# A change to a kernel

A Trainium2 kernel in raw Bass. Each change is traced through the code before it is run; then its result is given, and at the end why.

## The inputs

From the reference program:

~~~python
D_MODEL = 1024
BATCH = 1
SEQ = 512
DEPTH = 1
N_HEADS = 16
HEAD_DIM = 64
N_KV = 4
GROUP = N_HEADS // N_KV
ROPE_DIM = HEAD_DIM // 4
ROPE_THETA = 500000.0
CMP_BLOCK = 32
CMP_STRIDE = 16
CMP_HIDDEN = 4 * HEAD_DIM
SEL_BLOCK = 64
SEL_TOPK = 16
WINDOW = 512
Q_BLOCK = 128
CONV_DIM = D_MODEL
CONV_WIDTH = 31
D_FF = ((8 * D_MODEL // 3 + 255) // 256) * 256
EPS = 1e-6
SPLIT_SIZES = [N_HEADS * HEAD_DIM] + [N_KV * HEAD_DIM] * 6 + [3 * N_HEADS, CONV_DIM, CONV_DIM, D_MODEL, D_MODEL]
IN_COLS = sum(SPLIT_SIZES)
_first_inputs = first_inputs
_narrow_inputs = first_inputs
POOL_WINDOWS = (2, 4, 8, 16)
N_POOL_GROUPS = 4
POOL_WIDTH = D_MODEL // 2
POOL_GROUP = POOL_WIDTH // N_POOL_GROUPS
POOL_OUT_GROUP = D_MODEL // N_POOL_GROUPS
DN_HEADS = 8
DN_HEAD_DIM = 128
DN_WIDTH = DN_HEADS * DN_HEAD_DIM
CONV_K = 4
CHUNK = 64
D_FF_2 = 4 * D_MODEL
PLE_DIM = 256
LN_EPS = 1e-5
RMS_EPS = 1e-6
L2_EPS = 1e-6
DEEPNORM_ALPHA = (2.0 * DEPTH) ** 0.25
QKV_WIDTH = 3 * DN_WIDTH
def setup_inputs(seed=0):
    out = dict(first_inputs(seed))
    for name, value in second_inputs(seed + 1).items():
        if name != "x":
            out[name + "_2"] = value
    for name, value in third_inputs(seed + 2).items():
        if name != "x":
            out[name + "_3"] = value
    return out
def setup_inputs(seed=0):
    import zlib
    import numpy as np
    out = dict(_drawn_inputs(seed))
    spreads = {}
    factors = {'g_mix_3': 2.69, 'g_pe_3': 19.821, 'sinks_3': 4.763, 'rel_bias_3': 4.497}
    for name, (base, spread) in spreads.items():
        noise = np.random.default_rng([zlib.crc32(name.encode()), seed]).standard_normal(out[name].shape)
        drawn = base * np.exp(spread * noise) if base else spread * noise
        out[name] = __import__('jax').numpy.asarray(drawn.astype(out[name].dtype))
    for name, factor in factors.items():
        out[name] = (out[name] * factor).astype(out[name].dtype)
    return out
~~~

## The kernel

This version passes the check below. Parts that the changes do not touch are left out, as marked.

~~~python
import math
from contextlib import ExitStack
import numpy as np
import concourse.bass as bass
from concourse import mybir
F32 = mybir.dt.float32
F32R = mybir.dt.float32r
I32 = mybir.dt.int32
ALU = mybir.AluOpType
ACT = mybir.ActivationFunctionType
AX = mybir.AxisListType
P = 128
# ... lines 13 to 15 left out
TT = S // P
NH, DH, NKV = 16, 64, 4
GROUP = NH // NKV
# ... lines 19 to 100 left out
def build(nc, t, out, blocks=(1, 2, 3)):
    ctx = ExitStack()
    FIRST, COUNT, LAST, n_units = plan(blocks)
    with ctx:
# ... lines 105 to 465 left out
        def _(a):
# ... lines 467 to 667 left out
            def block_1():
# ... lines 669 to 747 left out
                token_major("token_major", 5, lambda k: [(V_TOK[:, k], slice(0, P))],
                            lambda k: ACT.Sigmoid if k == 4 else ACT.Copy,
                            lambda k: [query_high(n) for n in ((), (), (7, 6), (5, 4), (3, 2))[k]], whole=True)
                tables(SILU)
                def hidden_by_position(m):
                    a.activation(HID_T[:, m], bank[6 + m][0:124, 0:256], ACT.Silu).then_inc(hidden_ready, 1)
                def hidden_turned(m):
                    a.copy(HID[:, m].rearrange("p c n -> p (c n)"), bank[2 + m][:, 0:248]).then_inc(hidden_ready, 1)
                FC = FIRST["compress"]
                for k in range(1, 4):
                    pass_hi(FC + k, (FC + k) % 2)
                query_high(1)
                query_high(0)
                a.wait_ge(cmp_sum, 1)
                hidden_by_position(0)
                a.wait_ge(cmp_sum, 2)
                hidden_turned(0)
                a.wait_ge(pads_zero, 3)
                a.wait_ge(cmp_sum, 3)
                a.copy(KC_R[:, 0, :, 0:NCMP], bank[6][:, 0:124].rearrange("p (g n) -> p g n", g=NKV)).then_inc(kc_hi_made, 1)
                a.wait_ge(mm_done, FC + 4)
                hidden_by_position(1)
                split_hi(FC + 4, FC % 2)
                a.wait_ge(cmp_sum, 4)
                hidden_turned(1)
                tables(LOG_EXP)
                a.wait_ge(cmp_sum, 5)
                for q in range(TT):
                    ins = a.copy(VC_T[q * NC2:q * NC2 + NCMP, q], bank[7][0:NCMP, 0:NKV * DH])
                ins.then_inc(cmp_ready, 1)
                FA = FIRST["attn_gate"]
                a.wait_ge(blocks_made, 4)
                def keep_gate(p, at):
                    a.wait_ge(mm_done, FA + p + 1)
                    a.copy(GA[:, p], at).then_inc(act_read, 1)
                for p in range(2):
                    split_hi(FA + p + 1, (FA + p + 1) % 2)
                    keys_high(p, 0)
                    keys_high(p, 1)
                    keep_gate(p, bank[(FA + p) % 2])
                c.add("read", 8)
                def silus(first, end, base):
                    tables(SILU)
                    for k in range(first, end):
                        a.wait_ge(centered, base + KT + k + 1)
                        if k >= 2:
                            a.wait_ge(lo_made, 2 * KT + k - 1)
                        a.activation(tmp[:, k % 2], Z_OUT[:, k], ACT.Silu, bias=col(1, "conv_nb", k),
                                     scale=col(1, "conv_ng", k)).then_inc(full_made, 1)
                def exps(n):
                    b, kw = n % 2, (head_and_tile(n)[1] + 1) * P
                    a.wait_ge(neg_ready, n + 1)
                    if n >= 3:
                        a.wait_ge(tr_done, n - 2)
                    for j in range(2):
                        a.activation(by_tile(probabilities(n, j)[:, 0:kw]), score_branches(n)[:, j], ACT.Exp, bias=MX[:, b, j:j + 1],
                                     accum_out=SUMS[:, n % 4, j:j + 1]).then_inc(exp_done, 1)
                def scale_rows(n):
                    kw = (head_and_tile(n)[1] + 1) * P
                    a.wait_ge(factor_ready, n + 1)
                    a.wait_ge(exp_done, 2 * n + 2)
                    for j in range(2):
                        rows = probabilities(n, j)[:, 0:kw]
                        a.activation(rows, rows, ACT.Copy, scale=FACTOR[:, n % 2, j:j + 1]).then_inc(p_scaled, 1)
                def keep_pt(n):
                    h, qt = head_and_tile(n)
                    a.wait_ge(tr_done, n + 1)
                    if n >= 2:
                        a.wait_ge(pv_done, n // 2)
                    kw = (qt + 1) * P
                    a.copy(PT[:, n % 2, 0, 0:kw], bank[0][:, 0:kw]).then_inc(pt_kept, 1)
                    if qt == 0:
                        a.copy(PCT[:, h % 2], bank[0][:, P:2 * P]).then_inc(c_kept, 1)
                def compressed_exp(h):
                    a.wait_ge(c_shifted, h + 1)
                    a.activation(PC[:, h % 2, :, 0:NCMP], PC[:, h % 2, :, 0:NCMP], ACT.Exp).then_inc(c_exp, 1)
                compressed_exp(0)
                compressed_exp(1)
                exps(0)
                N = NH * TT
# ... lines 828 to 841 stand in the diff
                        split_hi(FA + 3 + n // 8, (FA + 3 + n // 8) % 2)
                a.wait_ge(lo_made, 2 * KT)
                base = c["centered"]
                split_hi(FIRST["conv_merge_gate"] + 1, (FIRST["conv_merge_gate"] + 1) % 2)
                for k in range(8):
                    U = FIRST["conv_merge_gate"] + k
                    a.wait_ge(mm_done, U + 1)
                    if k < 7:
                        split_hi(U + 2, U % 2)
                    a.activation(CONV_GATE[:, k], bank[U % 2][:], ACT.Sigmoid).then_inc(act_read, 1)
                    if k < 2:
                        for j in range(4 * k, 4 * k + 4):
                            a.activation(GA[:, j], GA[:, j], ACT.Sigmoid).then_inc(gates_open, 1)
                    if 1 <= k <= 3:
                        for j in ((0, 1), (2, 3, 4), (5, 6, 7))[k - 1]:
                            a.wait_ge(centered, base + j + 1)
                            square(tmp[:, j % 2], Z_OUT[:, j])
                    if k == 4:
                        rstd()
                    if k == 5:
                        silus(0, 4, base)
                    if k == 7:
                        silus(4, 8, base)
                c.add("centered", 2 * KT)
                c.add("read", 8)
                def residual_back(i, u, U, s):
                    if u == 1:
                        a.wait_ge(merged, 2 * i + 1)
                        a.dma_start(X[:, bass.ds(2 * i, 1), :], t["x"][:, bass.ds(2 * i, 1), :]).then_inc(x_back, 16)
                loop("conv_out", residual_back)
                a.dma_start(RING[:, 0:2], t["p2"]).then_inc(p_in, 16)
                a.wait_ge(merged, 8)
                a.dma_start(X[:, 1:KT:2], t["x"][:, 1:KT:2]).then_inc(x_back, 16)
                c.add("dve_read", 8)
                stage_with_operand("attn_out", 1, "g_ffn", B)
                load_consts(2)
                for q in range(3):
                    gated(f"ffn_up_{q}", ACT.Silu, q == 0, True)
                    if q < 2:
                        loop(f"ffn_down_{q}")
                        c.add("dve_read", 8)
                stage_with_shifted_sums("ffn_down_2")
            def put_aside(name, n, j, to):
                a.wait_ge(proj_done, 3 * n + j + 1) if j < 3 else a.wait_ge(mm_done, FIRST[name] + 1)
                a.copy(to, bank[2 + j][:]).then_inc(proj_kept, 1)
                c.add("proj_kept")
            def send_aside(src, to, read, sent):
                a.wait_ge(proj_read, read)
                a.wait_ge(proj_kept, c["proj_kept"])
                a.wait_ge(set_aside, sent) if sent else None
                a.dma_start(to, src).then_inc(set_aside, 16)
            def block_2():
                U = FIRST["proj_2"] + 1
                split_hi(U, U % 2)
                shifted_rstd()
                put_aside("proj_2", 0, 2, RING[:, 2])
                put_aside("proj_2", 0, 3, RING[:, 3])
                send_aside(RING, proj_rows[0, :, 0:4], 2, 0)
                def next_weights(k):
                    if k in (0, 3):
                        V = U + 1 + k // 3
                        split_hi(V, V % 2)
                norm_out(lambda k: edge_col("ln_in_g", k), lambda k: edge_col("ln_in_b", k), A, between=next_weights)
                a.wait_ge(set_aside, 16)
                a.wait_ge(mm_done, U + 1)
                for j in range(4):
                    a.copy(RING[:, j], bank[2 + j][:]).then_inc(proj_kept, 1)
                c.add("proj_kept", 4)
                send_aside(RING, proj_rows[0, :, 4:8], 2, 16)
                load_cols(2)
                def keep(dst):
                    def epilogue(i, u, U, s):
                        a.wait_ge(mm_done, U + 1)
                        a.copy(dst[:, bass.ds(2 * i + u, 1), :].rearrange("p a t -> p (a t)"), bank[s][:]).then_inc(act_read, 1)
                    return epilogue
                loop("pool_in", keep(U_POOL[:, :, 16:]), True)
                token_major("beta_a", 1, lambda k: [(BA, slice(0, 16))])
                for U in (FIRST["qkv"] + 1, FIRST["qkv"] + 2):
                    split_hi(U, U % 2)
                    if U == FIRST["qkv"] + 1:
# ... lines 922 to 1240 left out
        def _(v):
# ... lines 1242 to 1458 left out
            def block_1():
# ... lines 1460 to 1571 left out
                    with_rope = j >= 2 and QK_ORDER[j - 2] < 14
                    if with_rope:
                        rope(ROPED.index(QK_ORDER[j - 2]))
                    if 10 <= j < 14:
                        blocks_with_positions((j - 10) // 2, j % 2)
                    conv_taps(taken, taken + BESIDE[j], in_psum)
                    taken += BESIDE[j]
                rope(12)
                conv_taps(taken, taken + 6, in_psum)
                taken += 6
                rope(13)
                v.tensor_copy(K_RAW, QK[:, 8:12]).then_inc(raw_kept, 1)
                v.tensor_copy(Q_RAW, QK[:, 0]).then_inc(raw_kept, 1)
                v.wait_ge(raw_kept, 2)
                conv_taps(taken, taken + 3, in_psum)
                taken += 3
                for i in range(8):
                    v.wait_ge(q_hi_made, i + 1)
                    for h in (14 - 2 * i, 15 - 2 * i):
                        hi, lo, raw_q = query_parts(h)
                        ins = v.tensor_tensor(lo, raw_q, hi.bitcast(F32), ALU.subtract)
                    ins.then_inc(q_lo_made, 1)
                    n = -(-(EARLY - taken) // (8 - i))
                    conv_taps(taken, taken + n, in_psum)
                    taken += n
                for dst, name, width in ((IDENT_R, "ident", P), (CAUSAL_R, "causal", P), (CAUSAL_2R[:, P:], "causal", P),
                                         (CMP_MASK_R.rearrange("p (q n) -> p q n", q=TT)[:, :, 0:NCMP], "cmp_mask", TT * NCMP)):
                    src = const(1, name, width)
                    v.tensor_copy(dst, src if width == P else src.rearrange("p (q n) -> p q n", q=TT)).then_inc(masks_made, 1)
                v.wait_ge(kc_hi_made, 1)
                v.tensor_tensor(KC_R[:, 1, :, 0:NCMP], bank[6][:, 0:124].rearrange("p (g n) -> p g n", g=NKV),
                                KC_R[:, 0, :, 0:NCMP].bitcast(F32), ALU.subtract).then_inc(cmp_ready, 1)
                def keys_low(g, j):
                    own = key_half(g, 0, j, g % 2).bitcast(F32)
                    v.wait_ge(k_hi_made, 4 * g + 2 * j + 2)
                    for half in range(2):
                        v.tensor_tensor(key_half(g, 1, j, half), key_raw(g, j), own, ALU.subtract).then_inc(k_lo_made, 1)
                for g in range(2):
                    for j in range(2):
                        keys_low(g, j)
                gates_before = c["act_read"] + 8 + 16 + 5
                reads = gates_before + 8
                def maxima(n):
                    b = n % 2
                    v.wait_ge(qk_done, n + 1)
                    v.tensor_reduce(MX[:, b], score_branches(n), AX.XY, ALU.max, negate=True).then_inc(neg_ready, 1)
                def row_factor(n):
                    h, qt = head_and_tile(n)
                    v.wait_ge(exp_done, 2 * n + 2)
                    link(v.reciprocal(FACTOR[:, n % 2], SUMS[:, n % 4, :]))
                    v.tensor_tensor(FACTOR[:, n % 2], FACTOR[:, n % 2], V_TOK[:, 4, qt, NH + h:h + 2 * NH + 1:NH],
                                    ALU.mult).then_inc(factor_ready, 1)
                def keep_second_pt(n):
                    kw = (head_and_tile(n)[1] + 1) * P
                    v.wait_ge(tr_done, n + 1)
                    if n >= 2:
                        v.wait_ge(pv_done, n // 2)
                    v.tensor_copy(PT[:, n % 2, 1, 0:kw], bank[6][:, 0:kw]).then_inc(pt_kept, 1)
                def per_row(x):
                    return x.unsqueeze(2).to_broadcast([P, TT, NCMP])
                def compressed_shift(h):
                    v.wait_ge(c_scores, h + 1)
                    at = h % 2 * TT * NC2
                    sc = bank[5][:, at:at + TT * NC2].rearrange("p (q n) -> p q n", q=TT)[:, :, 0:NCMP]
                    link(v.tensor_reduce(CST, sc, AX.X, ALU.max))
                    if h >= 2:
                        v.wait_ge(tr_done, (h // 2 - 1) * 8 + h % 2 + 1)
                    v.tensor_tensor(PC[:, h % 2, :, 0:NCMP], sc, per_row(CST), ALU.subtract).then_inc(c_shifted, 1)
                def compressed_sum(h):
                    to, rows = CMP_FACTOR[:, h % 2], PC[:, h % 2, :, 0:NCMP]
                    v.wait_ge(c_exp, h + 1)
                    link(v.tensor_reduce(to, rows, AX.X, ALU.add))
                    link(v.reciprocal(to, to))
                    link(v.tensor_tensor(to, to, V_TOK[:, 4, :, h:h + 1].rearrange("p q a -> p (q a)"), ALU.mult))
                    v.tensor_tensor(rows, rows, per_row(to), ALU.mult).then_inc(c_scaled, 1)
                def keep_heads(hp):
                    v.wait_ge(pv_done, 4 * hp + 4)
                    v.tensor_copy(TURNED[:, hp], bank[7]).then_inc(o_read, 1)
                N = NH * TT
                v.wait_ge(pads_zero, 3)
# ... lines 1652 to 1674 stand in the diff
                        keep_heads((n - 10) // 8)
                v.wait_ge(o_read, 8)
                v.wait_ge(conv_done, KT)
                for k in range(KT):
                    add_chunk(Z_OUT, k)
                center(Z_OUT)
                variance()
                for k in range(KT):
                    v.tensor_tensor(Z_OUT[:, k], Z_OUT[:, k], stat[:, 1], ALU.mult).then_inc(centered, 1)
                split(KT, lambda k, to: None, B)
                v.wait_ge(act_read, reads + 8)
                v.wait_ge(gates_open, 8)
                first, made, used = FIRST["conv_out"], c["made"], c["dve_read"]
                with v.Fori(0, 4) as i:
                    for u in range(2):
                        n = 2 * i + u
                        z = Z[:, bass.ds(n, 1), TAPS - 1:].rearrange("p a t -> p (a t)")
                        hi = HI[A][:, bass.ds(n, 1), :].rearrange("p a t -> p (a t)")
                        lo = LO[A][:, bass.ds(n, 1), :].rearrange("p a t -> p (a t)")
                        g = GA[:, bass.ds(n, 1), :].rearrange("p a t -> p (a t)")
                        v.tensor_tensor(g, g, TURNED[:, bass.ds(n, 1), :].rearrange("p a t -> p (a t)"), ALU.mult).then_inc(attn_gated, 1)
                        v.wait_ge(mm_done, first + n + 1)
                        v.scalar_tensor_tensor(z, bank[(first + u) % 2][:], col(1, "b_conv_out", n),
                                               CONV_GATE[:, bass.ds(n, 1), :].rearrange("p a t -> p (a t)"),
                                               ALU.add, ALU.mult).then_inc(dve_read, 1)
                        v.wait_ge(dve_read, used + n + 1)
                        v.wait_ge(attn_gated, n + 1)
                        v.tensor_tensor(z, z, g, ALU.add).then_inc(merged, 1)
                        v.wait_ge(merged, n + 1)
                        v.tensor_copy(hi, z).then_inc(hi_made, 1)
                        v.wait_ge(hi_made, made + n + 1)
                        v.tensor_tensor(lo, z, hi.bitcast(F32), ALU.subtract).then_inc(lo_made, 1)
                c["act_read"] = reads + 8
                c.add("made", 8)
                c.add("dve_read", 8)
                v.wait_ge(x_back, 16 * 5)
                residual_add_operand("attn_out", 1, "g_ffn", B)
                variance()
                for q in range(3):
                    scaled_operands(f"ffn_up_{q}", A)
                    (residual_add if q < 2 else residual_add_final)(f"ffn_down_{q}")
                    if q == 0:
                        v.wait_ge(p_in, 32)
                        for k in range(2):
                            to_operand(RING[:, k], E2, k)
            def to_operand(src, dst, k):
                v.tensor_copy(HI[dst][:, k], src).then_inc(hi_made, 1)
                v.wait_ge(hi_made, c.add("made"))
                v.tensor_tensor(LO[dst][:, k], src, HI[dst][:, k].bitcast(F32), ALU.subtract).then_inc(lo_made, 1)
            def squared_relu(name, dst, scaled=False):
                first, made, used = FIRST[name], c["made"], c["dve_read"]
                v.wait_ge(mm_done, first)
                v.wait_ge(lo_made, made)
                with v.Fori(0, 4) as i:
                    for u in range(2):
                        n = 2 * i + u
                        v.wait_ge(mm_done, first + n + 1)
                        if made + u >= 2:
                            v.wait_ge(lo_made, made + n - 1)
                        o, y = bank[(first + u) % 2][:], tmp[:, u]
                        if scaled:
                            v.scalar_tensor_tensor(tmp[:, 2 + u], o, 0.0, stat[:, 1], ALU.max, ALU.mult).then_inc(dve_read, 1)
                            v.wait_ge(dve_read, used + n + 1)
                            v.tensor_tensor(y, tmp[:, 2 + u], tmp[:, 2 + u], ALU.mult).then_inc(relu_made, 1)
                            v.wait_ge(relu_made, c["relu"] + n + 1)
                        else:
                            v.tensor_scalar(tmp[:, 2 + u], o, 0.0, None, ALU.max).then_inc(relu_made, 1)
                            v.wait_ge(relu_made, c["relu"] + n + 1)
                            v.tensor_tensor(y, o, tmp[:, 2 + u], ALU.mult).then_inc(dve_read, 1)
                            v.wait_ge(dve_read, used + n + 1)
                        hi = HI[dst][:, bass.ds(n, 1), :].rearrange("p a t -> p (a t)")
                        lo = LO[dst][:, bass.ds(n, 1), :].rearrange("p a t -> p (a t)")
                        v.tensor_copy(hi, y).then_inc(hi_made, 1)
                        v.wait_ge(hi_made, made + n + 1)
                        v.tensor_tensor(lo, y, hi.bitcast(F32), ALU.subtract).then_inc(lo_made, 1)
                c.add("relu", 8)
                c.add("made", 8)
                c.add("dve_read", 8)
            def put_aside(n, to):
                for j in range(2):
# ... lines 1755 to 2185 left out
        def _(pe):
# ... lines 2187 to 2338 left out
            def block_1():
# ... lines 2340 to 2397 left out
                        ins = pe.matmul(bank[7][0:NCMP, g * DH:(g + 1) * DH], HID[:, 1, mt, g * NCMP:(g + 1) * NCMP], CW2V[:, mt],
                                        start=mt == 0, stop=mt == 1)
                ins.then_inc(cmp_sum, 1)
                FA = FIRST["attn_gate"]
                banks_free()
                for p in range(2):
                    unit(FA + p, (FA + p) % 2, A)
                pe.wait_ge(cmp_ready, 2)
                def scores(n):
                    h, qt = head_and_tile(n)
                    g, q = h // GROUP, QUERIES[:, h, qt * P:qt * P + P]
                    n_cols = 2 * (qt + 1) * P
                    if n % (4 * GROUP) == 0:
                        pe.wait_ge(k_lo_made, 4 * g + 4)
                    if n >= 2:
                        pe.wait_ge(exp_done, 2 * n - 2)
                    if n % 8 == 5 and h + 1 < NH:
                        pe.wait_ge(c_shifted, h + 3)
                    o = score_tile(n)
                    for a in range(0, n_cols, S):
                        e = min(a + S, n_cols)
                        pe.matmul(o[:, a:e], q, KEYS[:, g, 0, a:e], start=True, stop=False)
                        pe.matmul(o[:, a:e], q, KEYS[:, g, 1, a:e], start=False, stop=e < n_cols)
                    pe.matmul(o[:, n_cols - 2 * P:], IDENT_R, CAUSAL_2R, start=False, stop=True).then_inc(qk_done, 1)
                def compressed_scores(h):
                    g = h // GROUP
                    if h:
                        pe.wait_ge(c_shifted, h)
                    at = h % 2 * TT * NC2
                    pe.matmul(bank[5][:, at:at + TT * NC2], IDENT_R, CMP_MASK_R, start=True, stop=False, skip_group_check=True)
                    for qt in range(TT):
                        for x in range(2):
                            ins = pe.matmul(bank[5][:, at + qt * NC2:at + (qt + 1) * NC2], QUERIES[:, h, qt * P:qt * P + P], KC_R[:, x, g],
                                            start=False, stop=qt == TT - 1 and x == 1, skip_group_check=True)
                    ins.then_inc(c_scores, 1)
                def gate_filler(i):
                    U, k = FA + 2 + i // KT, i % KT
                    if k == 0:
                        pe.wait_ge(w_lo_ready, U + 1)
                        pe.wait_ge(act_read, c["act_read"] + 2 + i // KT)
                    ins = three(bank[1], w_hi[:, U % 2, k], w_lo[:, U % 2, k], HI[A][:, k], LO[A][:, k], k == 0, k == KT - 1)
                    if k == KT - 1:
                        ins.then_inc(mm_done, 1)
                def transposes(n):
                    h, qt = head_and_tile(n)
                    pe.wait_ge(p_scaled, 2 * n + 2)
                    if n >= 1:
                        pe.wait_ge(pt_kept, 2 * n)
                    if n % 8 in (1, 2):
                        pe.wait_ge(c_kept, n // 8 * 2 + n % 8)
                    if qt == 0:
                        pe.wait_ge(c_scaled, h + 1)
                        pe.transpose(bank[0][:, P:2 * P], PC_ROWS[:, h % 2], ident)
                    for j in range(2):
                        for k in range(qt + 1):
                            ins = pe.transpose(bank[6 * j][:, k * P:k * P + P], probabilities(n, j)[:, k * P:k * P + P], ident)
                    ins.then_inc(tr_done, 1)
                def values(n):
                    h, qt = head_and_tile(n)
                    g = h // GROUP
                    pe.wait_ge(pt_kept, 2 * n + 4)
                    pe.wait_ge(c_kept, h + 2)
                    if qt == 0 and h:
                        pe.wait_ge(o_read, h // 2)
                    def both_heads(v_rows, p_cols, start, stop):
                        for x in range(2):
                            ins = pe.matmul(bank[7][x * DH:x * DH + DH, qt * P:qt * P + P], v_rows, p_cols(x), start=start, stop=stop,
                                            tile_position=(0, x * DH), skip_group_check=True)
                        return ins
                    for j in range(2):
                        for k in range(qt + 1):
                            both_heads(V_TOK[:, 2 * j + g // 2, k, (g % 2) * DH:(g % 2) * DH + DH],
                                       lambda x: PT[:, x, j, k * P:k * P + P], j == 0 and k == 0, False)
                    both_heads(VC_T[:, qt, g * DH:(g + 1) * DH], lambda x: PCT[:, x], False, True).then_inc(pv_done, 1)
                pe.wait_ge(act_read, c["act_read"] + 2)
                pe.wait_ge(tok_kept, 5)
                pe.wait_ge(masks_made, 4)
                pe.wait_ge(q_lo_made, 8)
                pe.wait_ge(conv_done, KT * 3 // 4)
                N = NH * TT
# ... lines 2478 to 2492 stand in the diff
                for k in range(KT):
                    U = FIRST["conv_merge_gate"] + k
                    if k:
                        pe.wait_ge(act_read, c["act_read"] + k - 1)
                    unit(U, U % 2, A)
                    if k == 1:
                        pe.wait_ge(o_read, 8)
                        mean()
                    if k == 4:
                        sum_squares()
                c.add("act_read", KT)
                last["reader"] = "act_read"
                single("conv_out", dve_read, B, fresh=True)
                single("attn_out", dve_read, A, fresh=True)
                for q in range(3):
                    scaled_pairs(f"ffn_up_{q}", B, q == 0)
                    single(f"ffn_down_{q}", dve_read, A, COUNT[f"ffn_up_{q}"] // 2, fresh=True,
                           pivot=pivot(pivot_ready, 1, tmp[:, 3]) if q == 2 else None)
                    if q == 0:
                        c.add("made", 2)
            def next_block(b):
                if b == blocks[0]:
                    pe.wait_ge(params_in, 32)
                else:
                    pe.wait_ge(consts_in, 16 * blocks.index(b))
            def made(n):
                pe.wait_ge(lo_made, c.add("made", n))
            def projection(name, n, dst, wait_for=lambda j: None):
                U = FIRST[name] + n
                s = U % 2
                pe.wait_ge(w_lo_ready, U + 1)
                for j in range(KT):
                    if n == 0 and j == 4:
                        mean()
                    if n == 0 and j == 5:
                        sum_squares()
                    if j % 2 == 0:
                        wait_for(j // 2)
                    ins = three(bank[2 + j // 2][:], w_hi[:, s, j], w_lo[:, s, j], HI[dst][:, j % 2], LO[dst][:, j % 2], j % 2 == 0, j % 2 == 1)
                    if j % 2 and j < KT - 1:
                        ins.then_inc(proj_done, 1)
                ins.then_inc(mm_done, 1)
            def embed_2():
                abase = c["act_read"]
                banks_free(True)
                for n in range(KT):
                    U = FIRST["ple_2"] + n
                    if n == 1:
                        other_bank_free()
                    pe.wait_ge(act_read, abase + max(n - 1, 0))
                    unit(U, U % 2, A, made=c["made"] if n == 0 else None,
                         before_last=pivot(x_added, 1, X[:, 0]) if n == 1 else None)
                c.add("made", KT)
                c.add("act_read", 8)
                c.add("dve_read", 8)
            def embed_3():
                gbase = c["gate_scaled"]
                banks_free(True)
                for n in range(KT):
                    U = FIRST["ple_3"] + n
                    if n == 1:
                        other_bank_free()
                    if n >= 2:
                        pe.wait_ge(gate_scaled, gbase + n - 1)
                    unit(U, U % 2, B, made=c["made"] if n == 0 else None, before_last=sum_squares if n == 0 else None)
                squares = c["sq_added"]
                pe.wait_ge(sq_added, squares + KT - 3)
                for half, total in zip(HALVES, sum_bank):
                    pe.matmul(total[:, half], ones, stat[:, 1, half], start=True, stop=False)
                pe.wait_ge(sq_ready, KT * (squares // (KT - 1)) + KT - 1)
                for half, total in zip(HALVES, sum_bank):
                    pe.matmul(total[:, half], ones, tmp[:, 0, half], start=False, stop=False)
                for i, (half, total) in enumerate(zip(HALVES, sum_bank)):
                    pe.wait_ge(sq_added, squares + KT - 3 + i + 1)
                    pe.matmul(total[:, half], ones, tmp[:, 1, half], start=False, stop=True).then_inc(sq_summed, 1)
                c.add("made", KT)
                c.add("act_read", 8)
                c.add("dve_read", 8)
                c.add("gate_scaled", 8)
            def block_2():
# ... lines 2573 to 2754 left out
            def block_3():
# ... lines 2756 to 2783 left out
                def scores(m):
                    h, st = m // 4, 3 - m % 4
                    o = bank[2 + m % 3][:, 0:S - P * st]
                    if m >= 3:
                        pe.wait_ge(a_ready, m - 2)
                    pe.matmul(o, sb_keys(h)[:, st * P:st * P + P], QA[:, h // 2, st * P:],
                              start=True, stop=False, skip_group_check=True)
                    pe.matmul(o[:, 0:P], IDENT_R, CAUSAL_R, start=False, stop=False, skip_group_check=True).then_inc(z_ready, 1)
# ... lines 2792 to 2851 left out
                for i in range(34):
                    if i < 32:
                        scores(i)
# ... lines 2855 to 2890 left out
def units(w):
    K, N = w.shape
    n = -(-N // P)
    u = np.zeros((n, P, KT, P), np.float32)
    w = np.pad(w, ((0, 0), (0, n * P - N)))
# ... lines 2896 to 2903 left out
def stream_1(z):
    w = z["w_in"]
    edges = np.cumsum([0] + [NH * DH] + [NKV * DH] * 6 + [3 * NH] + [D] * 4)
# ... lines 2907 to 2992 left out
~~~

## The check

Each version is built for the chip and then run in the instruction-level simulator with its race detector on. The run must end, and the outputs must be finite and agree with the reference within bounds. A version can fail by a data race, a semaphore race, a deadlock, NaN or inf, wrong values, a read of memory that it has not written, or a refusal by the build. The simulator fills memory that was never written with NaN and refuses most reads of bytes that still belong to an earlier tile. The race detector takes semaphore waits and drains, with what follows from them, as order. Queue order serves between TensorE's matmuls and transposes, except in the row-tile case below; on another engine it does not order a compute instruction's write after an earlier compute instruction's read, whatever the distance. It also counts as data races, when nothing orders them, two engines on one PSUM bank and 32-partition quadrant, reads included; two matmuls from different row tiles of one tiling mode into one bank and quadrant; and two Pool instructions in which different Q7 cores both read or both write the same 16 partitions, the cores being counted from each operand's start partition. A wait on an engine's compute instruction covers its earlier compute instructions. Most reads of SBUF or PSUM bytes last written under another tensor's name are refused, padding included.

## Change 1, to the kernel above

~~~diff
--- before.py
+++ after.py
@@ -828,14 +828,14 @@
                 for n in range(N + 2):
                     if n >= 2:
                         keep_pt(n - 2)
+                    if n + 1 < N:
+                        exps(n + 1)
                     if n < N:
                         scale_rows(n)
                     if n % 8 == 7 and n // 8 < 6:
                         keep_gate(n // 8 + 2, bank[1])
                     if n % 8 in (2, 4) and n // 8 + 1 < NH // 2:
                         compressed_exp(n // 8 * 2 + 2 + (n % 8 == 4))
-                    if n + 1 < N:
-                        exps(n + 1)
                     if 3 <= n < 7:
                         keys_high(2 + (n - 3) // 2, (n - 3) % 2)
                     if n % 8 == 2 and n // 8 < 6:
@@ -1652,23 +1652,24 @@
                 compressed_shift(0)
                 compressed_shift(1)
                 maxima(0)
+                maxima(1)
                 v.wait_ge(tok_kept, 5)
                 for q in range(TT):
                     link(v.tensor_scalar(V_TOK[:, 4, q, 0:NH], V_TOK[:, 4, q, 0:NH], const(1, "cmp_valid", 1, q), None, ALU.mult))
                 compressed_sum(0)
                 compressed_sum(1)
                 for n in range(N + 3):
+                    later = n // 8 + 1 < NH // 2
+                    if later and n % 8 in (1, 3):
+                        compressed_shift(n // 8 * 2 + 2 + (n % 8 == 3))
+                    if 2 <= n < N + 2:
+                        keep_second_pt(n - 2)
                     if n < N:
                         row_factor(n)
-                    if 2 <= n < N + 2:
-                        keep_second_pt(n - 2)
-                    if n + 1 < N:
-                        maxima(n + 1)
-                    if n // 8 + 1 < NH // 2:
-                        if n % 8 in (1, 3):
-                            compressed_shift(n // 8 * 2 + 2 + (n % 8 == 3))
-                        if n % 8 in (4, 6):
-                            compressed_sum(n // 8 * 2 + 2 + (n % 8 == 6))
+                    if n + 2 < N:
+                        maxima(n + 2)
+                    if later and n % 8 in (4, 6):
+                        compressed_sum(n // 8 * 2 + 2 + (n % 8 == 6))
                     if 4 <= n < 8:
                         keys_low(2 + (n - 4) // 2, n % 2)
                     if n >= 10 and (n - 10) % 8 == 0:
@@ -2478,15 +2479,16 @@
                 compressed_scores(0)
                 compressed_scores(1)
                 scores(0)
+                scores(1)
                 for n in range(N + 2):
                     if n < 6 * KT:
                         gate_filler(n)
-                    if n + 1 < N:
-                        scores(n + 1)
+                    if 1 <= n <= N:
+                        transposes(n - 1)
+                    if n + 2 < N:
+                        scores(n + 2)
                     if n % 8 in (0, 2) and n // 8 + 1 < NH // 2:
                         compressed_scores(n // 8 * 2 + 2 + (n % 8 == 2))
-                    if 1 <= n <= N:
-                        transposes(n - 1)
                     if n % 2 and n >= 3:
                         values(n - 3)
                 c.add("act_read", 8)
~~~

### Trace

1. The hunks, in order.
 - ACT loop: `exps(n + 1)` moves ahead of `scale_rows(n)`. It touches the score banks, MX, SUMS, `probabilities`, `exp_done`, `neg_ready`, `tr_done`.
 - DVE prologue: `maxima(1)` is added (MX[:, 1], `qk_done`, `neg_ready`).
 - DVE loop: `compressed_shift` moves from near the end of the trip to its top, `keep_second_pt(n - 2)` now precedes `row_factor(n)`, and `maxima(n + 1)` becomes `maxima(n + 2)`. It touches banks 5 and 6, CST, PC, PT, FACTOR, `c_shifted`, `pt_kept`, `tr_done`.
 - PE prologue: `scores(1)` is added.
 - PE loop: `transposes(n - 1)` moves ahead of the scores, and `scores(n + 1)` becomes `scores(n + 2)`. It touches banks 0 and 6, the score tiles and `qk_done`.

2. ACT: does the earlier `exps(n + 1)` overwrite anything live or lack a source? `exps(m)` waits `neg_ready >= m + 1` and, for m >= 3, `tr_done >= m - 2`, so transposes(m-3) is over; those waits travel with the function. The number of probability buffers is in unseen lines, but the guard is the unchanged one. SUMS has four slots. `exps(m)` rewrites the slot of m-4, read by row_factor(m-4); maxima(m) is now issued in DVE trip m-2 after row_factor(m-2), so its `neg_ready` covers that read.

3. FACTOR has two slots. Does `row_factor(n)` overwrite what `scale_rows(n - 2)` reads? `row_factor` waits `exp_done >= 2n + 2`. `exps(n)` is issued in ACT trip n-1, after trip n-2's `scale_rows(n - 2)`, and a wait on an engine's compute instruction covers its earlier compute instructions. The `exp_done` wait closes it.

4. MX has two slots. `maxima(n + 2)` rewrites the slot `exps(n)` reads. It waits `qk_done >= n + 3`, and `scores(n + 2)` itself waited `exp_done >= 2(n+2) - 2 = 2n + 2`, which is exps(n). The same wait protects the score tile. For the prologue, `maxima(1)` waits `qk_done >= 2`, supplied by the added `scores(1)`, which as n < 2 has no exp wait. Closed.

5. Bank 5 is written by `compressed_scores`, and the wait `if n % 8 == 5 ... c_shifted, h + 3` shows that a score tile reaches it too. The definitions of `score_tile` and `head_and_tile` are left out; the pairing in `values` indicates h = 2(n//8) + n%2. At PE trip 8, `scores(10)` waits `exp_done >= 18`, so every score tile through 8 has been read before `compressed_scores(4)`. `scores(13)` in trip 11 waits `c_shifted >= 6`, met by compressed_shift(5) at the top of DVE trip 11. No conflict appears in those lines.

6. Now `compressed_shift` at the top of the DVE trip. Its own waits on other engines are:
 `v.wait_ge(c_scores, h + 1)` and, for h >= 2, `v.wait_ge(tr_done, (h // 2 - 1) * 8 + h % 2 + 1)`.
 It runs at n % 8 = 1 with h = 2(n//8) + 2, and at n % 8 = 3 with one more.
 Question: can the transposes it demands complete before the rest of that DVE trip runs?

7. First trips. At n = 1, h = 2 and the wait is `tr_done >= 1`, so transposes(0). That is in PE trip 1, needs `p_scaled >= 2` and `c_scaled >= 1`, and skips `pt_kept` because n = 0. It is met: scale_rows(0) needs row_factor(0) in DVE trip 0. At n = 3, h = 3 and the wait is `tr_done >= 2`, so transposes(1). It waits `pt_kept >= 2`, that is keep_pt(0) and keep_second_pt(0), the latter in DVE trip 2. Met. So the first head pair goes through.

8. Next trip of this kind: n = 9, `later` is 2 < 8, h = 4. The wait is `tr_done >= (2 - 1) * 8 + 0 + 1 = 9`. Each `transposes` increments `tr_done` once, so nine means transposes(8) has finished.
 transposes(8) has `if n >= 1: pe.wait_ge(pt_kept, 2 * n)`, so `pt_kept >= 16`.
 `pt_kept` gets one from each keep_pt on ACT and one from each keep_second_pt on DVE. Sixteen needs both for tiles 0 to 7.
 keep_second_pt(7) is called at n - 2 = 7, in DVE trip 9, below the `compressed_shift(4)` call. The old order had it above.

9. Could another increment supply the sixteenth count? ACT gives keep_pt(0) to keep_pt(7), eight. keep_pt(8) first waits `tr_done >= 9`, the same missing event. DVE has given keep_second_pt(0) to (6), seven. The total stops at 15. The absolute thresholds in `values` (`2 * n + 4`) agree with a count of two per tile from zero.

10. Could the DVE get past its wait? VectorE's queue is strict FIFO by the Trainium skill's page on PSUM, and the wait stands in its own program, so keep_second_pt(7) is not issued until `tr_done` reaches 9. PE stands at `transposes(8)` in trip 9. TensorE's reordering concerns only weight loads pulled ahead of matmuls; it cannot skip this wait.

11. Is trip 9 really reached? PE trip 8: transposes(7) needs `pt_kept >= 14`, where keep_second_pt(6) is in DVE trip 8 and keep_pt(6) in ACT trip 8. keep_second_pt(6) waits `pv_done >= 3`, given by values(4) in PE trip 7, whose `pt_kept >= 12` is met in trip 7. `scores(10)` waits exps(8), issued in ACT trip 7. `compressed_scores(4)` follows and supplies `c_scores = 5`. DVE then runs row_factor(8) and maxima(10), enters trip 9, does the reduce and stops on `tr_done`. ACT runs keep_pt(7), exps(10), and stops in scale_rows(9) on `factor_ready >= 10`, which row_factor(9) on the blocked DVE would give. All three engines stand still.

12. Remaining place: n = 11, h = 5 needs `tr_done >= 10`, so transposes(9) with `pt_kept >= 18`; keep_second_pt(8) is in trip 10, earlier. Only the n % 8 = 1 calls from the second pair on are circular.

13. Weighing: steps 2 to 5 show no earlier race in the printed lines. The cycle of step 8, DVE on `tr_done >= 9` and PE on `pt_kept >= 16`, holds on every schedule, since it follows from program order and absolute counts. The forecast is a deadlock at trip 9.

Verdict before the run: it deadlocks (chance of passing: 2 in 100).

### Result

The version deadlocked.

~~~text
DeadlockException: Deadlock detected!
simulate(): machine quiescent with 18 timeline(s) still parked — deadlock:
  core 0 I-11046: parked on SemWait { wait: SyncWait { sync_type: semaphore, id: 144, ant_name: Some("pt_kept"), wait_mode: sem_ge_imm, wait_value: Some(16), wait_reg: None }, receive_overhead_ns: 12 }
  core 0 I-1128: parked on SemWait { wait: SyncWait { sync_type: semaphore, id: 148, ant_name: Some("factor_ready"), wait_mode: sem_ge_imm, wait_value: Some(10), wait_reg: None }, receive_overhead_ns: 4 }
  core 0 I-163: parked on SemWait { wait: SyncWait { sync_type: semaphore, id: 108, ant_name: Some("w_hi_ready"), wait_mode: sem_ge_imm, wait_value: Some(46), wait_reg: None }, receive_overhead_ns: 35 }
[cut]
~~~

## Trying a fix

Step 8 found this fault. The parked `pt_kept` wait for 16 is `transposes(8)`, short of `keep_second_pt(7)`; the `factor_ready` wait for 10 is `scale_rows(9)` behind the same VectorE stop. This repair issues that copy before `compressed_shift(4)`. The rest is cut.

~~~diff
--- before.py
+++ after.py
@@ -1661,8 +1661,8 @@
                 for n in range(N + 3):
                     later = n // 8 + 1 < NH // 2
+                    if 2 <= n < N + 2:
+                        keep_second_pt(n - 2)
                     if later and n % 8 in (1, 3):
                         compressed_shift(n // 8 * 2 + 2 + (n % 8 == 3))
-                    if 2 <= n < N + 2:
-                        keep_second_pt(n - 2)
                     if n < N:
                         row_factor(n)
~~~

`keep_second_pt(7)` needs `tr_done` 8 and `pv_done` 3, both supplied before `transposes(8)`, so `pt_kept` reaches 16 and `compressed_shift(4)` gets its 9. `scores(13)` needs `c_shifted` 6, which now also follows `keep_second_pt(9)`; that copy waits only for `transposes(9)` and `values(6)`, both from earlier PE trips. The remaining risk is a race in bank 5 through the unseen `score_tile`, hidden until now; the printed waits make it unlikely. Chance of passing: 90 in 100.

The patched version passed the check.

The run confirms the forecast: the reordered version ends with correct outputs, though it was not run on a chip. The patch cures the fault, and the calls named in change 1 keep their new places apart from this swap. `compressed_shift` gives up the very top of its trip and stands behind one copy. By the code, below `row_factor(n)` would serve too. The pass proves no other hunk alone, and the worry over bank 5 was a guess at the left-out `score_tile`.

## Why change 1 failed

The deciding rule comes from the code: an engine runs its own waits in program order, and the thresholds are absolute. Before the change, `compressed_shift` came after `keep_second_pt(n - 2)` in its trip, and that order protected these lines. A chip would hang too (not run): the Trainium skill's page on debugging hangs lists an unsatisfiable set of semaphore waits as a cause.

The trace in hindsight. The forecast was right. Step 8 decided it, with step 9's count and step 11's parked positions, and those three steps hold.

Step 7 names only `pt_kept` for `transposes(1)`. It leaves out `p_scaled >= 4`, which `scale_rows(1)` meets, `c_kept >= 1`, which `keep_pt(0)` meets, and, by the pairing of step 5, `c_scaled >= 2`, which `compressed_sum(1)` meets. Step 2 leans on the unseen count of probability buffers, and step 5 on the unseen `score_tile` and `head_and_tile`.

The patched version keeps the earlier `exps`, the two-ahead `maxima` and `scores`, and the moved `transposes`, so the simulator found no race in them under the repaired order. The failing run itself stopped at trip 9 and settles nothing past that.

To carry over. When a call that carries its own wait is moved up within an engine's loop, list the increments that the calls it now precedes would give, and check with real counts in the first trip and in a later one that the awaited increment does not itself wait, directly or through another engine, for one of them.
